# A change to a kernel

A Trainium2 kernel in raw Bass. Each change is traced through the code before it is run; then its result is given, and at the end why.

## The inputs

From the reference program:

~~~python
D_MODEL = 1024
BATCH = 1
SEQ = 256
DEPTH = 2
DEC_BATCH = 8
DEC_SEQ = 1
PAST_LEN = 2048
PAGE_SIZE = 128
POOL_WIDTH = D_MODEL // 2
LRU_WIDTH = D_MODEL - POOL_WIDTH
MIX_WIDTH = POOL_WIDTH + LRU_WIDTH
IN_WIDTH = POOL_WIDTH + 2 * LRU_WIDTH
POOL_WINDOWS = (2, 4, 8, 16)
N_POOL_GROUPS = len(POOL_WINDOWS)
POOL_GROUP_DIM = POOL_WIDTH // N_POOL_GROUPS
POOL_BUF = max(POOL_WINDOWS) - 1
N_LRU_HEADS = 8
LRU_HEAD_DIM = LRU_WIDTH // N_LRU_HEADS
CONV_WIDTH = 4
LRU_C = 8.0
D_FF = 128 * int(round(8 * D_MODEL / 3 / 128))
N_MOD = 9
ALPHA = (2 * DEPTH) ** 0.25
BETA = (8 * DEPTH) ** -0.25
LN_EPS = 1e-5
kernel_name = "hybrid_pool_rglru_macaron_deepnorm_step"
_drawn_inputs = setup_inputs
def setup_inputs(seed: int = 0) -> dict:
    key = jax.random.key(seed)
    ks = jax.random.split(key, 32)
    f32 = jnp.float32
    n = lambda k, s, sc: jax.random.normal(k, s, f32) * sc
    u = jax.random.uniform(ks[20], (DEPTH, LRU_WIDTH), f32, 0.9, 0.999)
    s = u ** (1.0 / LRU_C)
    lam = jnp.log(s) - jnp.log1p(-s)
    return {
        "x_prompt": n(ks[0], (BATCH, SEQ, D_MODEL), 1.0),
        "x_sample": n(ks[1], (DEC_BATCH, DEC_SEQ, D_MODEL), 1.0),
        "state_pool": n(ks[2], (DEPTH, DEC_BATCH, POOL_BUF, POOL_WIDTH), 1.0),
        "state_conv": n(ks[3], (DEPTH, DEC_BATCH, CONV_WIDTH - 1, LRU_WIDTH), 1.0),
        "state_rglru": n(ks[4], (DEPTH, DEC_BATCH, LRU_WIDTH), 0.5),
        "c_prompt": n(ks[5], (BATCH, D_MODEL), 1.0),
        "c_sample": n(ks[6], (DEC_BATCH, D_MODEL), 1.0),
        "w_ada": n(ks[7], (DEPTH, D_MODEL, N_MOD * D_MODEL), 0.1 * D_MODEL ** -0.5),
        "b_ada": n(ks[8], (DEPTH, N_MOD * D_MODEL), 0.01),
        "ffn1_wgu": n(ks[9], (DEPTH, D_MODEL, 2 * D_FF), D_MODEL ** -0.5),
        "ffn1_wdown": n(ks[10], (DEPTH, D_FF, D_MODEL), BETA * D_FF ** -0.5),
        "w_in": n(ks[11], (DEPTH, D_MODEL, IN_WIDTH), D_MODEL ** -0.5),
        "w_out": n(ks[12], (DEPTH, MIX_WIDTH, D_MODEL), BETA * MIX_WIDTH ** -0.5),
        "w_pool": n(ks[13], (DEPTH, N_POOL_GROUPS, POOL_GROUP_DIM, POOL_GROUP_DIM), POOL_GROUP_DIM ** -0.5),
        "pool_scale": 1.0 + n(ks[14], (DEPTH, POOL_WIDTH), 0.1),
        "conv_w": n(ks[15], (DEPTH, CONV_WIDTH, LRU_WIDTH), CONV_WIDTH ** -0.5),
        "conv_b": n(ks[16], (DEPTH, LRU_WIDTH), 0.01),
        "w_rg_a": n(ks[17], (DEPTH, N_LRU_HEADS, LRU_HEAD_DIM, LRU_HEAD_DIM), LRU_HEAD_DIM ** -0.5),
        "b_rg_a": n(ks[18], (DEPTH, LRU_WIDTH), 0.01),
        "w_rg_x": n(ks[19], (DEPTH, N_LRU_HEADS, LRU_HEAD_DIM, LRU_HEAD_DIM), LRU_HEAD_DIM ** -0.5),
        "b_rg_x": n(ks[21], (DEPTH, LRU_WIDTH), 0.01),
        "lru_lambda": lam,
        "ffn2_wgu": n(ks[22], (DEPTH, D_MODEL, 2 * D_FF), D_MODEL ** -0.5),
        "ffn2_wdown": n(ks[23], (DEPTH, D_FF, D_MODEL), BETA * D_FF ** -0.5),
        "ln_g": 1.0 + n(ks[24], (DEPTH, 3, D_MODEL), 0.02),
        "ln_b": n(ks[25], (DEPTH, 3, D_MODEL), 0.02),
    }
def setup_inputs(seed=0):
    import zlib
    import numpy as np
    out = dict(_drawn_inputs(seed))
    spreads = {}
    factors = {'b_rg_a': 26.194, 'b_rg_x': 8.0}
    for name, (base, spread) in spreads.items():
        noise = np.random.default_rng([zlib.crc32(name.encode()), seed]).standard_normal(out[name].shape)
        drawn = base * np.exp(spread * noise) if base else spread * noise
        out[name] = __import__('jax').numpy.asarray(drawn.astype(out[name].dtype))
    for name, factor in factors.items():
        out[name] = (out[name] * factor).astype(out[name].dtype)
    return out
~~~

## The kernel

This version passes the check below. Parts that the changes do not touch are left out, as marked.

~~~python
from contextlib import ExitStack
import concourse.bass as bass
from concourse import mybir
from concourse.alu_op_type import AluOpType as ALU
ACT = mybir.ActivationFunctionType
F32 = mybir.dt.float32
F32R = mybir.dt.float32r
AX_X = mybir.AxisListType.X
P = 128
SLOTS = 3
ADA_SLOTS = 4
WINDOWS = (2, 4, 8, 16)
class Own:
    def __init__(self, eng, sem):
        self.eng, self.sem, self.n = eng, sem, 0
    def did(self, ins):
        ins.then_inc(self.sem, 1)
        self.n += 1
    def wait(self):
        self.eng.wait_ge(self.sem, self.n)
# ... lines 21 to 23 left out
def trunk(nc: bass.Bass, x_prompt, x_sample, state_pool, state_conv, state_rglru, c_prompt, c_sample,
# ... lines 25 to 27 left out
    DEPTH, D, _ = w_in.shape
    TP = x_prompt.shape[1]
    B = x_sample.shape[0]
    T = TP + B
    DT = D // P
    FT = ffn1_wdown.shape[1] // P
    WT = pool_scale.shape[1] // P
    BUF = state_pool.shape[2]
    CW = conv_w.shape[1]
    NMOD = w_ada.shape[2] // D
    HD = w_rg_a.shape[2]
    C = 1 + B
# ... lines 40 to 43 left out
    UP_UNITS, DOWN_UNITS, IN_UNITS, OUT_UNITS = FT, 12, 6, 6
    UNITS = 2 * (UP_UNITS + DOWN_UNITS) + IN_UNITS + OUT_UNITS
    UP = (0, UP_UNITS + DOWN_UNITS + IN_UNITS + OUT_UNITS)
    DOWN = (UP[0] + UP_UNITS, UP[1] + UP_UNITS)
    IN = DOWN[0] + DOWN_UNITS
    OUT = IN + IN_UNITS
    ALL_UNITS = DEPTH * UNITS
# ... lines 51 to 57 left out
        return 16 * P
    S1, SC1, G1, S2, SC2, G2, S3, SC3, G3 = range(NMOD)
# ... lines 60 to 82 stand in the diff
    with ExitStack() as ctx:
        def sb(name, shape, dt=F32, c=ctx):
            return c.enter_context(nc.sbuf_tensor(name, shape, dt))
        def sem(name):
            return ctx.enter_context(nc.semaphore(name))
# ... lines 88 to 90 left out
        ada_raw = sb("ada_raw", [P, ADA_SLOTS, DT // 2, D // 2])
        x = sb("x", [P, DT, T])
        z = sb("z", [P, DT, T])
        with ExitStack() as c0:
            m_hi = sb("m_hi", [P, DT, T], F32R, c0)
        sqs = sb("sqs", [P, DT, T])
        m_lo = sb("m_lo", [P, DT, T], F32R)
# ... lines 98 to 112 left out
            sq = sb("sq", [P, DT, T], c=c3)
# ... lines 114 to 130 left out
        part = sb("part", [P, HALVES, P])
        coef = sb("coef", [P, 2, DT, C])
        spare = sb("spare", [P, 1])
        mod = sb("mod", [P, NMOD, DT, C])
        cT = sb("cT", [P, DT, 32])
# ... lines 136 to 141 stand in the diff
        s_rows = sb("s_rows", [P, WT * P])
        pT = sb("pT", [P, DEPTH, NMOD * DT + 6 * DT])
        qT = sb("qT", [P, DEPTH, 9 * WT])
# ... lines 145 to 150 left out
        wp = sb("wp", [P, WT, P])
        wg = sb("wg", [P, 2, WT, P])
        bank = [ctx.enter_context(nc.psum_tensor(f"bank{i}", [P, 512], F32)) for i in range(8)]
        MEAN, VAR = 4, 5
        ROWS = 2
        GATES = ((0, 0, 4), (0, 1, 5), (1, 0, 0), (1, 1, 1), (0, 2, 2), (0, 3, 3), (1, 2, 0), (1, 3, 1))
        def bias_mod(l):
            return pT[:, l, 0:NMOD * DT].rearrange("p (v m) -> p v m", v=NMOD)
# ... lines 159 to 166 left out
        PSC, CB, BA, BX, LAM = 0, 5, 6, 7, 8
# ... lines 168 to 170 left out
        param_landed = [sem(f"param_landed{l}") for l in range(DEPTH)]
        w_landed = [sem(f"w_landed{i}") for i in range(SLOTS)]
        ada_landed = [sem(f"ada_landed{i}") for i in range(ADA_SLOTS)]
# ... lines 174 to 178 left out
        units_done = sem("units_done")
# ... lines 180 to 183 left out
        ada_used = sem("ada_used")
        hi_split = sem("hi_split")
        gate_done = sem("gate_done")
# ... lines 187 to 198 stand in the diff
        first_sum = sem("first_sum")
# ... lines 200 to 208 left out
        rstd_ready = sem("rstd_ready")
# ... lines 210 to 216 stand in the diff
        gates_read = sem("gates_read")
# ... lines 218 to 229 left out
        rows_ready = sem("rows_ready")
# ... lines 231 to 236 stand in the diff
        fin_copied = sem("fin_copied")
# ... lines 238 to 246 left out
        def ready(eng, g):
            eng.wait_ge(lo_split, g + 1)
        block = ctx.enter_context(nc.Block())
        @block.sync
        def _(sync):
            def load_unit(g):
                l, u, slot = g // UNITS, g % UNITS, g % SLOTS
                if g >= SLOTS:
                    ready(sync, g - SLOTS)
                if u < DOWN[0] or UP[1] <= u < DOWN[1]:
                    f = int(u >= UP[1])
                    half = raw[:, slot].rearrange("p (h k c) -> p h k c", h=2, c=P)
                    for h in range(2):
                        sync.dma_start(half[:, h], gu_view[f][l, h, u - UP[f]]).then_inc(w_landed[slot], 16)
                elif u < IN or u >= DOWN[1]:
                    f = int(u >= DOWN[1])
                    pair, third = divmod(u - DOWN[f], 3)
                    dst = raw[:, slot].rearrange("p (k c) -> p k c", c=2 * P)
                    for a, b in ((0, 4), (4, 7)):
                        sync.dma_start(dst[:, a:b], down_view[f][l, third, pair, :, a:b])\
                            .then_inc(w_landed[slot], 16)
                elif u < OUT:
                    dst = raw[:, slot].rearrange("p (k c) -> p k c", c=2 * P)
                    for k in (0, 4):
                        sync.dma_start(dst[:, k:k + 4], in_view[l, u - IN, :, k:k + 4]).then_inc(w_landed[slot], 16)
                else:
                    m, n, kh = OUT_PLAN[u - OUT]
                    dst = raw[:, slot, 0:4 * n * P].rearrange("p (k c) -> p k c", c=n * P)
                    for k in (0, 2):
                        sync.dma_start(dst[:, k:k + 2],
                                       out_view[l, :, 4 * kh + k:4 * kh + k + 2, m * P:(m + n) * P])\
# ... lines 278 to 291 stand in the diff
            y_view = y_prompt.rearrange("o (a p) d -> p (o a) d", p=P)
            sync.wait_ge(fin_read, 2)
            sync.dma_start(y_view[:, :, 0:D // 2], x_rows[:, :, 0:D // 2]).then_inc(y_stored, 16)
            sync.wait_ge(fin_copied, 2)
            sync.dma_start(y_view[:, :, D // 2:D], x_rows[:, :, D // 2:D]).then_inc(y_stored, 16)
# ... lines 297 to 300 left out
        def _(pool):
            pool.memset(ident[:], 0.0).then_inc(consts, 1)
            pool.memset(mean_w[:], 1.0 / D).then_inc(consts, 1)
            pool.memset(shift_w[:], 1.0 / (4 * P)).then_inc(consts, 1)
            pool.memset(cT[:], 0.0).then_inc(consts, 1)
            pool.memset(eps[:], EPS).then_inc(consts, 1)
            pool.memset(wg[:], 0.0).then_inc(consts, 1)
# ... lines 308 to 313 left out
            pool.affine_select(out=ident[:], in_=ident[:], compare_op=ALU.not_equal, fill=1.0, base=0,
# ... lines 315 to 343 stand in the diff
            def finish_x(l, i):
# ... lines 345 to 347 left out
                for m in range(DT):
                    pool.wait_ge(less_mean, n * DT + m + 1)
                    pool.tensor_tensor(x[:, m], z[:, m], rstd[:], ALU.mult).then_inc(x_scaled, 1)
                    pool.wait_ge(x_scaled, n * DT + m + 1)
                    pool.tensor_scalar(x[:, m], x[:, m], ln_g_of(l, i)[:, m:m + 1], ln_b_of(l, i)[:, m:m + 1],
                                       ALU.mult, ALU.add).then_inc(x_ready, 1)
# ... lines 354 to 369 left out
            pool.wait_ge(stored, DEPTH * 2 * 16)
            pool.wait_ge(rows_stored, DEPTH * 6 * 16)
        N_CONSTS = 7 + WT + sum(w - 1 for w in WINDOWS)
        @block.tensor
        def _(pe):
            def transpose_rows(out, rows):
                return pe.transpose(out, rows, ident[0:rows.shape[0], 0:rows.shape[0]])
            pe.wait_ge(consts, N_CONSTS)
            pe.wait_ge(c_silu, 1)
            for m in range(DT):
                t = transpose_rows(bank[0][:, m * C:(m + 1) * C], c_rows[:, m * P:(m + 1) * P])
            t.then_inc(init_out, 1)
            pe.wait_ge(x_landed, 32)
# ... lines 383 to 393 stand in the diff
                mm = pe.matmul(out, lo, r_hi, start=False, stop=stop)
                if stop and done is not None:
                    mm.then_inc(done, 1)
                return mm
            def weight(slot, i):
                return w_hi[:, slot, i * P:(i + 1) * P], w_lo[:, slot, i * P:(i + 1) * P]
            def stat(out, w, src, start, stop):
# ... lines 401 to 411 stand in the diff
                        pe.wait_ge(ada_landed[c], (a + 1) * 16)
                    for g in range(4):
                        mm = pe.matmul(b[32 * g:32 * g + 32, 0:P], cT[:, k, :],
                                       ada_raw[:, c, k % 4, g * P:(g + 1) * P], start=k == 0, stop=k == DT - 1,
                                       tile_position=(0, 32 * g))
# ... lines 417 to 429 stand in the diff
            def beside(g):
                if g in FIRST_HALF:
                    ada_part(FIRST_HALF[g], 0)
# ... lines 433 to 436 left out
            def keep_warm(b, n):
                for _ in range(n):
                    pe.matmul(b[:, 0:P], ident[:], ident[:], start=True, stop=True)
            def prepare(l, b0, b1):
                for m in range(WT):
# ... lines 442 to 463 stand in the diff
                    if n >= 3:
                        pe.wait_ge(gate_read, turn - 2)
                    for k in range(DT):
                        product(bank[b][:, 0:T], *weight(g % SLOTS, k), m_hi[:, k], m_lo[:, k],
                                k == 0, k == DT - 1, gate_done)
                    if n >= 3:
                        pe.wait_ge(up_read, turn - 2)
# ... lines 471 to 480 stand in the diff
                h0_turn = (2 * l + f) * FT
# ... lines 482 to 532 left out
            def turn_rows(l):
                for i, (src, end) in enumerate(((up, BUF + T), (ul, CW - 1 + T), (hs, T))):
                    for m in range(WT):
                        mm = pe.matmul(bank[ROWS][32 * i:32 * i + 32, m * P:(m + 1) * P],
                                       src[:, m, end - 32:end], ident[:], start=True, stop=True,
                                       tile_position=(0, 32 * i))
                mm.then_inc(rows_out, 1)
            def mixer(l, vector):
                g0 = l * UNITS + IN
                ready(pe, g0)
                ready(pe, g0 + 1)
                for k in range(DT):
                    pe.wait_ge(m_ready, l * MODS + DT + k + 1)
                    for u in range(2):
                        for i in range(2):
                            mm = product(bank[2 * u + i][:, 0:T], *weight((g0 + u) % SLOTS, 2 * k + i),
                                         m_hi[:, k], m_lo[:, k], k == 0, k == DT - 1,
                                         units_done if i else None)
                ada_turns(vector)
# ... lines 552 to 558 stand in the diff
                            if i >= 6:
# ... lines 560 to 566 left out
                    for i in range(2):
                        for k in range(DT):
                            mm = product(bank[2 * (u % 3) + i][:, 0:T], *weight((g0 + u) % SLOTS, 2 * k + i),
                                         m_hi[:, k], m_lo[:, k], k == 0, k == DT - 1)
                    mm.then_inc(units_done, 1)
# ... lines 572 to 576 left out
                gap = vector + 1
# ... lines 578 to 580 left out
                g0 = l * UNITS + OUT
                pe.wait_ge(ypool_done, l * WT + WT)
                pe.wait_ge(gates_read, l * 2 + 2)
                for i, (m0, w, kh) in enumerate(OUT_PLAN):
                    ready(pe, g0 + i)
# ... lines 586 to 592 stand in the diff
                        for k in range(4):
                            mm = product(bank[m0 + m][:, 0:T], *weight((g0 + i) % SLOTS, k * w + m),
                                         m_hi[:, 4 * kh + k], m_lo[:, 4 * kh + k],
                                         kh == 0 and k == 0, kh == 1 and k == 3)
# ... lines 597 to 613 stand in the diff
                vector = l * NMOD + (S3, SC3)[l]
                ada_part(vector, 0)
# ... lines 616 to 619 left out
                    keep_warm(bank[6], 12)
# ... lines 621 to 635 stand in the diff
                    c = (2 * (m % 2) + a) * P
                    t = pe.transpose(bank[m // 2][:, c:c + P], x[:, m, a * P:(a + 1) * P], ident[:])
# ... lines 638 to 640 left out
        def _(act):
            act.dma_start(c_rows[0:1, :], c_prompt).then_inc(c_landed, 16)
            act.dma_start(c_rows[1:C, :], c_sample).then_inc(c_landed, 16)
# ... lines 644 to 655 left out
            def ada_copy(a, h):
                act.wait_ge(ada_used, a * CHUNKS + 2 * h + 2)
                act.activation(part[:, h], bank[ADA_BANK[a][h]][:, 0:P], ACT.Copy).then_inc(part_ready, 1)
            def ada_copies(a):
                ada_copy(a, 0)
                ada_copy(a, 1)
# ... lines 662 to 666 left out
            def square(out, src, ready, count):
                act.wait_ge(ready, count)
                act.activation(out, src, ACT.Square).then_inc(squared, 1)
            def deviation(n):
                act.wait_ge(var_ready, n // 3 * 2 + n % 3 // 2 + 1)
                act.activation(rstd[:], rstd[:], ACT.Sqrt, bias=eps[:]).then_inc(std_ready, 1)
# ... lines 673 to 675 left out
            def high(l, i):
                n = 3 * l + i - 1
                first = (l * 3 + i) * DT
                for m in range(DT):
                    act.wait_ge(scaled, n * DT + m + 1)
# ... lines 681 to 704 stand in the diff
                    if n:
                        split(g + 2)
                    beside(g - 1)
                    act.wait_ge(gate_done, turn + 1)
                    act.activation(gate_act[:], bank[2 * (n % 3)][:, 0:T], ACT.Silu).then_inc(gate_read, 1)
                    act.wait_ge(up_read, turn + 1)
                    act.activation(h_hi[:, n], h_full[:], ACT.Copy).then_inc(h_hi_done, 1)
# ... lines 712 to 730 left out
            def mixer(l, vector):
# ... lines 732 to 779 left out
                act.activation(m_hi[:, WT:], z[:, WT:], ACT.Copy).then_inc(m_hi_done, 1)
# ... lines 781 to 788 left out
                act.activation(s_rows[0:96], bank[ROWS][0:96, :], ACT.Copy).then_inc(rows_ready, 1)
                if l:
# ... lines 791 to 803 stand in the diff
                down_phase(l, 0)
                split(l * UNITS + IN + 2)
# ... lines 806 to 816 left out
            for m in range(DT):
                act.wait_ge(scaled, 5 * DT + m + 1)
                act.activation(x[:, m], x[:, m], ACT.Identity, bias=ln_b_of(1, 2)[:, m:m + 1]).then_inc(final_x, 1)
# ... lines 820 to 825 left out
        def _(dve):
            own = Own(dve, vector_steps)
            dve.wait_ge(consts, N_CONSTS)
# ... lines 829 to 835 stand in the diff
                if g >= ALL_UNITS:
                    return
                n = width(g)
# ... lines 839 to 860 stand in the diff
                    finish_vector(FIRST_HALF[g - 2])
            def coefficients(l, i):
# ... lines 863 to 869 stand in the diff
                own.did(dve.tensor_tensor(coef[:, 1], coef[:, 1], mod[:, shift], ALU.add))
# ... lines 871 to 889 stand in the diff
            def residual(tiles, gate, base, done):
                own.wait()
# ... lines 892 to 895 left out
                own.wait()
                for m, b in tiles:
                    dve.tensor_tensor(z[:, m, TP:T], stmp[:, m], base[:, m, TP:T], ALU.add).then_inc(done, 1)
# ... lines 899 to 905 left out
            def normalise(l, i, late):
                n = l * 3 + i
                ln, lm = (l, i + 1) if i < 2 else (l + 1, 0)
                first = highs(ln, lm)
# ... lines 910 to 912 left out
                def full(m):
                    dve.scalar_tensor_tensor(sq[:, m, 0:TP], z[:, m, 0:TP], coef[:, 0, m, 0:1], rstd[:, 0:TP],
                                             ALU.mult, ALU.mult).then_inc(scaled, 1)
                def low(m):
                    dve.wait_ge(m_hi_done, first + (m + 2 if m else 1))
# ... lines 918 to 920 left out
                full(0)
                own.then(dve.tensor_tensor(samples, z[:, :, TP:T], rstd[:, TP:T].unsqueeze(1).broadcast_to([P, DT, B]),
# ... lines 923 to 929 stand in the diff
                   .then_inc(m_ready, 1)
                full(1)
                for m in range(2, DT):
# ... lines 933 to 936 left out
                    low(m - 1).then_inc(m_ready, 1)
                low(DT - 1).then_inc(m_ready, 1)
            def negative_lambda(l):
                own.did(dve.tensor_scalar(sp[:, 2], q_of(l, LAM), -1.0, None, ALU.mult))
                own.wait()
                dve.tensor_tensor(sp[:, 3], sp[:, 2], q_of(l, LAM), ALU.min).then_inc(lam_ready, 1)
                dve.wait_ge(lam_ready, l + 1)
            def softplus(l):
# ... lines 945 to 952 left out
                for d in (15, 13, 11, 9, 7, 5, 3):
                    own.then(dve.scalar_tensor_tensor(p, p, 1.0 / d, z2, ALU.add, ALU.mult))
                own.then(dve.scalar_tensor_tensor(p, p, 1.0, zz, ALU.add, ALU.mult))
# ... lines 956 to 967 stand in the diff
                for m in range(WT):
                    own.did(dve.tensor_copy(uls[:, l, m, :, 0:CW - 1],
                                            turned[:, m, 0:B * (CW - 1)].rearrange("p (b t) -> p b t", b=B)))
                dve.tensor_copy(h0[:, l], turned[:, :, 24:24 + B]).then_inc(prep_read, 1)
                for m in range(WT):
                    o = dve.tensor_copy(us[:, l, m, :, 0:BUF],
                                        b0[:, m * B * BUF:(m + 1) * B * BUF].rearrange("p (b t) -> p b t", b=B))
                    if m < WT - 1:
                        own.did(o)
                    else:
                        o.then_inc(prep_read, 1)
            def up_phase(l, f):
                for n in range(UP_UNITS):
                    g, turn = l * UNITS + UP[f] + n, (2 * l + f) * FT + n
                    if n:
                        split(g + 2)
# ... lines 984 to 992 stand in the diff
                    dve.tensor_tensor(h_full[:], gate_act[:], bank[2 * (n % 3) + 1][:, 0:T], ALU.mult)\
                       .then_inc(up_read, 1)
                    dve.wait_ge(h_hi_done, turn + 1)
                    dve.tensor_tensor(h_lo[:, n], h_full[:], h_hi[:, n].bitcast(F32), ALU.subtract)\
                       .then_inc(h_ready, 1)
# ... lines 998 to 1053 left out
            def mixer(l, vector):
# ... lines 1055 to 1167 left out
                for m in (2, 3, 4, 5, 6, 7):
                    if m in (4, 7):
                        dve.wait_ge(units_done, g0 + (5 if m == 4 else 6))
# ... lines 1171 to 1174 left out
                    if m < 5:
                        dve.wait_ge(evicted, n * DT + m + 1)
                        own.wait()
# ... lines 1178 to 1181 left out
                    dve.tensor_tensor(z[:, a:a + 2], z[:, a:a + 2], wide(bank[MEAN][:, 0:T], 2), ALU.subtract)\
                       .then_inc(less_mean, 2)
# ... lines 1184 to 1206 stand in the diff
                down_phase(l, 0)
# ... lines 1208 to 1261 left out
~~~

## The check

Each version is built for the chip and then run in the instruction-level simulator with its race detector on. The run must end, and the outputs must be finite and agree with the reference within bounds. A version can fail by a data race, a semaphore race, a deadlock, NaN or inf, wrong values, a read of memory that it has not written, or a refusal by the build. The simulator fills memory that was never written with NaN and refuses most reads of bytes that still belong to an earlier tile. The race detector takes semaphore waits and drains, with what follows from them, as order. Queue order serves between TensorE's matmuls and transposes, except in the row-tile case below; on another engine it does not order a compute instruction's write after an earlier compute instruction's read, whatever the distance. It also counts as data races, when nothing orders them, two engines on one PSUM bank and 32-partition quadrant, reads included; two matmuls from different row tiles of one tiling mode into one bank and quadrant; and two Pool instructions in which different Q7 cores both read or both write the same 16 partitions, the cores being counted from each operand's start partition. A wait on an engine's compute instruction covers its earlier compute instructions. Most reads of SBUF or PSUM bytes last written under another tensor's name are refused, padding included.

## Change 1, to the kernel above

~~~diff
--- before.py
+++ after.py
@@ -60,23 +60,26 @@
     CHUNKS = 4
     HALVES = 2
     VECTORS = DEPTH * NMOD
-    AFTER = {2: (7, 1), 3: (14, 1), 4: (20, 1), 5: (26, 1), 6: (32, 0), 7: (38, 0), 8: (52, 1), 9: (60, 1),
+    AFTER = {2: (9, 1), 3: (15, 1), 4: (20, 1), 5: (26, 1), 6: (32, 0), 7: (38, 0), 8: (53, 1), 9: (60, 1),
              10: (68, 1), 11: (77, 0), 12: (85, 1), 13: (92, 1), 14: (98, 1), 15: (104, 1), 16: (110, 0),
              17: (122, 0)}
     FIRST_HALF = {AFTER[a][0]: a for a in AFTER if AFTER[a][1]}
-    ADA_BANK = {a: (6, 7, 6, 6) for a in range(VECTORS)}
-    ADA_BANK[0], ADA_BANK[1] = (6, 7, 3, 3), (6, 7, 6, 5)
-    ADA_BANK[17] = (0, 1, 6, 6)
-    LOAD_BEHIND = {2: (4, 5)}
+    ADA_BANK = {a: (6, 7, 6) for a in range(2, VECTORS)}
+    ADA_BANK[17] = (0, 1, 6)
+    LOAD_BEHIND = {2: (5, 6)}
     for a in range(3, VECTORS):
         first, apart = AFTER[a - 1]
         LOAD_BEHIND[a] = (first + 6, first + 6 + apart)
+    LOAD_BEHIND[8], LOAD_BEHIND[17] = (47, 48), (115, 116)
     BEHIND = {}
     for a, units in LOAD_BEHIND.items():
         for h, u in enumerate(units):
             BEHIND.setdefault(u, []).append((a, h))
-    N_PARAM = 17
-    N_ROWS = 12
+    SLICE = 2 * P
+    SLICES = D // SLICE
+    N_BIAS = 3
+    N_ROWS = 9
+    N_HEADS = 5
     STATS = 3 * DEPTH
     MODS = 3 * DT + 2
     HIGHS = 3 * (DT + 1) + 2
@@ -136,6 +139,7 @@
         ident = sb("ident", [P, P])
         mean_w = sb("mean_w", [P, P])
         shift_w = sb("shift_w", [P, P])
+        sum_w = sb("sum_w", [P, 32])
         eps = sb("eps", [P, 1])
         stmp = sb("stmp", [P, DT, B])
         inv_head = sb("inv_head", [P, WT, 16])
@@ -187,12 +191,16 @@
         h_hi_done = sem("h_hi_done")
         h_ready = sem("h_ready")
         scaled = sem("scaled")
-        m_full = sem("m_full")
         m_hi_done = sem("m_hi_done")
         m_ready = sem("m_ready")
         part_ready = sem("part_ready")
         mod_out = sem("mod_out")
-        half_out = sem("half_out")
+        slice_part = sem("slice_part")
+        slice_out = sem("slice_out")
+        slice_read = sem("slice_read")
+        bias_out = sem("bias_out")
+        bias_landed = sem("bias_landed")
+        heads_landed = sem("heads_landed")
         mod_read = sem("mod_read")
         prep_out = sem("prep_out")
         prep_read = sem("prep_read")
@@ -210,7 +218,6 @@
         less_mean = sem("less_mean")
         x_scaled = sem("x_scaled")
         x_ready = sem("x_ready")
-        coef_ready = sem("coef_ready")
         sample_full = sem("sample_full")
         up_copied = sem("up_copied")
         ul_copied = sem("ul_copied")
@@ -231,6 +238,7 @@
         c_silu = sem("c_silu")
         init_out = sem("init_out")
         init_read = sem("init_read")
+        init_read_act = sem("init_read_act")
         final_x = sem("final_x")
         fin_out = sem("fin_out")
         fin_read = sem("fin_read")
@@ -278,14 +286,21 @@
                             .then_inc(w_landed[slot], 16)
             def load_ada(a, chunks):
                 for c in chunks:
-                    if a:
-                        sync.wait_ge(ada_used, (a - 1) * CHUNKS + c + 1)
+                    sync.wait_ge(ada_used, (a - 1) * CHUNKS + c + 1)
                     sync.dma_start(ada_raw[:, c], ada_view[a // NMOD, a % NMOD, c // 2, c % 2])\
                         .then_inc(ada_landed[c], 16)
-            load_ada(0, range(CHUNKS))
-            load_unit(0)
-            load_ada(1, range(CHUNKS))
-            for g in range(1, ALL_UNITS):
+            def load_slice(i):
+                c, first = i % ADA_SLOTS, i % 2 * D + i // 2 * SLICE
+                if i >= ADA_SLOTS:
+                    sync.wait_ge(ada_used, i - ADA_SLOTS + 1)
+                sync.dma_start(ada_raw[:, c].rearrange("p k d -> p (k d)").rearrange("p (k d) -> p k d", d=SLICE),
+                               w_ada[0].rearrange("(k p) d -> p k d", p=P)[:, :, first:first + SLICE])\
+                    .then_inc(ada_landed[c], 16)
+            for i in range(2 * SLICES):
+                load_slice(i)
+                if i in (1, 3):
+                    load_unit(i // 2)
+            for g in range(2, ALL_UNITS):
                 load_unit(g)
                 for a, h in BEHIND.get(g, ()):
                     load_ada(a, (2 * h, 2 * h + 1))
@@ -315,29 +330,35 @@
                                pattern=[[-1, P]], channel_multiplier=1).then_inc(consts, 1)
             def load(l, dst, src):
                 pool.dma_start(dst, src).then_inc(param_landed[l], 16)
+            lw = lambda a, l: a[l].rearrange("(r c) -> r c", c=P)
+            nb, nl = NMOD * DT, 3 * DT
+            def load_bias(l):
+                for dst, src in ((p_rows[l][0:nb, :], lw(b_ada, l)),
+                                 (p_rows[l][nb:nb + nl, :], ln_g[l].rearrange("i (r c) -> (i r) c", c=P)),
+                                 (p_rows[l][nb + nl:nb + 2 * nl, :], ln_b[l].rearrange("i (r c) -> (i r) c", c=P))):
+                    pool.dma_start(dst, src).then_inc(bias_landed, 16)
             def load_rows(l):
-                lw = lambda a: a[l].rearrange("(r c) -> r c", c=P)
-                nb, nl = NMOD * DT, 3 * DT
-                load(l, p_rows[l][0:nb, :], lw(b_ada))
-                load(l, p_rows[l][nb:nb + nl, :], ln_g[l].rearrange("i (r c) -> (i r) c", c=P))
-                load(l, p_rows[l][nb + nl:nb + 2 * nl, :], ln_b[l].rearrange("i (r c) -> (i r) c", c=P))
-                load(l, q_rows[l][0:WT, :], lw(pool_scale))
+                load(l, q_rows[l][0:WT, :], lw(pool_scale, l))
                 load(l, q_rows[l][WT:5 * WT, :], conv_w[l].rearrange("k (r c) -> (k r) c", c=P))
                 for i, a in ((5, conv_b), (6, b_rg_a), (7, b_rg_x), (8, lru_lambda)):
-                    load(l, q_rows[l][i * WT:(i + 1) * WT, :], lw(a))
+                    load(l, q_rows[l][i * WT:(i + 1) * WT, :], lw(a, l))
                 load(l, st_rows[l][0:B * BUF, :], state_pool[l].rearrange("b t d -> (b t) d"))
                 load(l, r_rows[l][0:B * (CW - 1), :], state_conv[l].rearrange("b t d -> (b t) d"))
                 load(l, r_rows[l][24:24 + B, :], state_rglru[l])
             def load_heads(l):
-                load(l, wp[:], w_pool[l].rearrange("g c d -> c g d"))
+                pool.dma_start(wp[:], w_pool[l].rearrange("g c d -> c g d")).then_inc(heads_landed, 16)
                 for k, a in enumerate((w_rg_a, w_rg_x)):
                     for e in range(2):
                         heads = a[l].rearrange("(m e) i j -> e i m j", e=2)[e]
-                        load(l, wg[HD * e:HD * (e + 1), k, :, HD * e:HD * (e + 1)], heads)
+                        pool.dma_start(wg[HD * e:HD * (e + 1), k, :, HD * e:HD * (e + 1)], heads)\
+                            .then_inc(heads_landed, 16)
+            load_bias(0)
+            ready(pool, 1)
             load_rows(0)
+            load_bias(1)
+            load_rows(1)
+            ready(pool, 5)
             load_heads(0)
-            ready(pool, 3)
-            load_rows(1)
             for l in range(DEPTH):
                 pool.dma_start(pool_sample[l, :, 0:BUF - 1], state_pool[l, :, 1:BUF]).then_inc(stored, 16)
                 pool.dma_start(conv_sample[l, :, 0:CW - 2], state_conv[l, :, 1:CW - 1]).then_inc(stored, 16)
@@ -383,11 +404,15 @@
             for m in range(DT):
                 b = bank[1 + m % 4]
                 if m >= 4:
-                    pe.wait_ge(init_read, m - 2)
+                    if m % 2:
+                        pe.wait_ge(init_read_act, (m - 3) // 2)
+                    else:
+                        pe.wait_ge(init_read, (m - 4) // 2 + 2)
                 for a in range(TP // P):
                     transpose_rows(b[:, a * P:(a + 1) * P], x_rows[:, a, m * P:(m + 1) * P])
                 transpose_rows(b[:, TP:T], xs_rows[:, m * P:(m + 1) * P]).then_inc(init_out, 1)
-            pe.wait_ge(init_read, 1 + DT)
+            pe.wait_ge(bias_landed, N_BIAS * 16)
+            transpose_rows(bank[5][:, 0:120], p_rows[0][0:120, :]).then_inc(bias_out, 1)
             def product(out, hi, lo, r_hi, r_lo, start, stop, done=None):
                 pe.matmul(out, hi, r_hi, start=start, stop=False)
                 pe.matmul(out, hi, r_lo, start=False, stop=False)
@@ -401,11 +426,12 @@
                 return pe.matmul(out[:, 0:T], w[:], src, start=start, stop=stop)
             def ada_part(a, h):
                 b = bank[ADA_BANK[a][h]]
-                if a == 3:
+                if a == 2:
                     pe.wait_ge(prep_read, 4)
-                if a > 1:
-                    pe.wait_ge(mod_read, a)
-                    pe.wait_ge(part_ready, a * HALVES + h - 1)
+                    pe.wait_ge(slice_read, 2 * SLICES)
+                else:
+                    pe.wait_ge(mod_read, a - 2)
+                    pe.wait_ge(part_ready, (a - 3) * HALVES + h + 1)
                 for k in range(DT):
                     c = 2 * h + k // 4
                     if k % 4 == 0:
@@ -417,13 +443,11 @@
                     if k % 4 == 3:
                         mm.then_inc(ada_used, 1)
             def ada_turn(a, h):
-                pe.wait_ge(part_ready, a * HALVES + h + 1)
-                b = bank[ADA_BANK[a][2 + h]]
+                pe.wait_ge(part_ready, (a - 2) * HALVES + h + 1)
+                b = bank[ADA_BANK[a][2]]
                 mm = pe.transpose(b[:, (h + 1) * P:(h + 2) * P], part[:, h], ident[:])
                 if h:
                     mm.then_inc(mod_out, 1)
-                elif a == 1:
-                    mm.then_inc(half_out, 1)
             def ada_turns(a):
                 ada_turn(a, 0)
                 ada_turn(a, 1)
@@ -442,22 +466,59 @@
                     transpose_rows(b0[:, m * 120:(m + 1) * 120], st_rows[l][0:B * BUF, m * P:(m + 1) * P])
                 for m in range(WT):
                     transpose_rows(b1[:, m * 32:(m + 1) * 32], r_rows[l][:, m * P:(m + 1) * P])
-                transpose_rows(b1[:, 128:248], p_rows[l][0:120, :])
+                if l:
+                    transpose_rows(b1[:, 128:248], p_rows[l][0:120, :])
                 transpose_rows(b1[:, 248:284], q_rows[l][0:36, :]).then_inc(prep_out, 1)
-            def up_phase(l, f, together, vector):
+            def products(l, f, k):
                 g0 = l * UNITS + UP[f]
-                for j in range(together):
-                    ready(pe, g0 + j)
-                for k in range(DT):
-                    pe.wait_ge(m_ready, l * MODS + f * (DT + 2 + DT) + k + 1)
-                    for j in range(together):
-                        product(bank[2 * j][:, 0:T], *weight((g0 + j) % SLOTS, k), m_hi[:, k], m_lo[:, k],
-                                k == 0, k == DT - 1, gate_done)
-                        product(bank[2 * j + 1][:, 0:T], *weight((g0 + j) % SLOTS, DT + k), m_hi[:, k], m_lo[:, k],
-                                k == 0, k == DT - 1, units_done)
+                pe.wait_ge(m_ready, l * MODS + f * (DT + 2 + DT) + k + 1)
+                for j in range(2):
+                    product(bank[2 * j][:, 0:T], *weight((g0 + j) % SLOTS, k), m_hi[:, k], m_lo[:, k],
+                            k == 0, k == DT - 1, gate_done)
+                    product(bank[2 * j + 1][:, 0:T], *weight((g0 + j) % SLOTS, DT + k), m_hi[:, k], m_lo[:, k],
+                            k == 0, k == DT - 1, units_done)
+            def slices(q):
+                for i in (2 * q, 2 * q + 1):
+                    b, src = bank[6 + i % 2], ada_raw[:, i % ADA_SLOTS].rearrange("p k d -> p (k d)")
+                    pe.wait_ge(ada_landed[i % ADA_SLOTS], (i // ADA_SLOTS + 1) * 16)
+                    if i >= 2:
+                        pe.wait_ge(slice_read, i - 1)
+                    for k in range(DT):
+                        g = k % 4
+                        mm = pe.matmul(b[32 * g:32 * g + 32, 0:SLICE], cT[:, k, :],
+                                       src[:, k * SLICE:(k + 1) * SLICE], start=k < 4, stop=k >= 4,
+                                       tile_position=(0, 32 * g))
+                    mm.then_inc(ada_used, 1)
+                for i in (2 * q, 2 * q + 1):
+                    pe.wait_ge(slice_part, i + 1)
+                    for j in range(2):
+                        mm = pe.matmul(bank[6 + i % 2][:, SLICE + 32 * j:SLICE + 32 * j + 32], part[:, j],
+                                       sum_w[:], start=True, stop=True)
+                    mm.then_inc(slice_out, 1)
+            def first_units():
+                slices(0)
+                pe.wait_ge(init_read, 1 + DT // 2)
+                pe.wait_ge(init_read_act, DT // 2)
+                ready(pe, 0)
+                for q in range(1, SLICES):
+                    slices(q)
+                    if q == 1:
+                        ready(pe, 1)
+                    products(0, 0, 2 * q - 2)
+                    products(0, 0, 2 * q - 1)
+                products(0, 0, DT - 2)
+                products(0, 0, DT - 1)
+            def up_phase(l, f, vector):
+                g0 = l * UNITS + UP[f]
+                if l == 0 and f == 0:
+                    first_units()
+                else:
+                    ready(pe, g0 + 1)
+                    for k in range(DT):
+                        products(l, f, k)
                 if vector is not None:
                     ada_turns(vector)
-                for n in range(together, UP_UNITS):
+                for n in range(2, UP_UNITS):
                     g, turn = g0 + n, (2 * l + f) * FT + n
                     b = 2 * (n % 3)
                     ready(pe, g)
@@ -471,10 +532,14 @@
                     for k in range(DT):
                         product(bank[b + 1][:, 0:T], *weight(g % SLOTS, DT + k), m_hi[:, k], m_lo[:, k],
                                 k == 0, k == DT - 1, units_done)
-                    if l == 0 and f == 0 and n == 11:
-                        pe.wait_ge(param_landed[1], N_ROWS * 16)
-                        pe.wait_ge(mod_read, 3)
-                        prepare(1, bank[6], bank[7])
+                    if l == 0 and f == 0 and n in (5, 7):
+                        pe.wait_ge(param_landed[n // 7], N_ROWS * 16)
+                        if n == 5:
+                            pe.wait_ge(slice_read, 2 * SLICES)
+                        else:
+                            pe.wait_ge(prep_read, 2)
+                            pe.wait_ge(bias_landed, DEPTH * N_BIAS * 16)
+                        prepare(n // 7, bank[6], bank[7])
                     beside(g)
             def down_phase(l, f):
                 n = l * 3 + 2 * f
@@ -552,7 +617,7 @@
                 for u in range(2, IN_UNITS):
                     if u == 5:
                         pe.wait_ge(gates_read, l * 2 + 1)
-                        pe.wait_ge(param_landed[l], N_PARAM * 16)
+                        pe.wait_ge(heads_landed, (l + 1) * N_HEADS * 16)
                         for i, (kind, m, b) in enumerate(GATES):
                             if i in (0, 4):
                                 pe.wait_ge(xc_ready, l * 2 + i // 4 + 1)
@@ -586,7 +651,7 @@
                     if i == 1 and l == 0:
                         ada_turns(gap)
                     if i == 2 and l == 0:
-                        pe.wait_ge(mod_read, gap + 1)
+                        pe.wait_ge(mod_read, gap - 1)
                     if i % 3 == 0:
                         pe.wait_ge(m_ready, l * MODS + 2 * DT + kh + 1)
                     for m in range(w):
@@ -597,17 +662,7 @@
                         if kh and m < w - 1:
                             mm.then_inc(tile_done, 1)
                     mm.then_inc(units_done, 1)
-            ada_part(0, 0)
-            ada_part(0, 1)
-            ada_turns(0)
-            ada_part(1, 0)
-            pe.wait_ge(param_landed[0], N_PARAM * 16)
-            prepare(0, bank[0], bank[1])
-            ada_turn(1, 0)
-            ada_part(1, 1)
-            ada_turn(1, 1)
-            pe.wait_ge(prep_read, 2)
-            up_phase(0, 0, 1, None)
+            up_phase(0, 0, None)
             for l in range(DEPTH):
                 down_phase(l, 0)
                 ffn_stats(l, 0)
@@ -621,15 +676,15 @@
                 else:
                     ada_part(17, 0)
                     ada_part(17, 1)
-                    pe.wait_ge(part_ready, VECTORS * HALVES)
+                    pe.wait_ge(part_ready, (VECTORS - 2) * HALVES)
                 pe.wait_ge(rows_ready, l + 1)
-                up_phase(l, 1, 2, 17 if l else None)
+                up_phase(l, 1, 17 if l else None)
                 down_phase(l, 1)
                 ffn_stats(l, 1)
                 if l == 0:
                     ada_part(11, 0)
                     ada_part(11, 1)
-                    up_phase(1, 0, 2, 11)
+                    up_phase(1, 0, 11)
             for m in range(DT):
                 pe.wait_ge(final_x, m + 1)
                 for a in range(TP // P):
@@ -681,24 +736,18 @@
                     act.activation(m_hi[:, m, 0:TP], sq[:, m, 0:TP], ACT.Identity, bias=coef[:, 1, m, 0:1])\
                        .then_inc(m_hi_done, 1)
                     if m == 0:
-                        act.wait_ge(sample_full, n + 3)
+                        act.wait_ge(sample_full, n + 1 + SLICES)
                         act.activation(m_hi[:, :, TP:T], sq[:, :, TP:T], ACT.Copy).then_inc(m_hi_done, 1)
-            def first_input(piece, m0, n):
-                def full(m):
-                    act.activation(sq[:, m, 0:TP], x[:, m, 0:TP], ACT.Identity, scale=coef[:, 0, m, 0:1],
-                                   bias=coef[:, 1, m, 0:1]).then_inc(m_full, 1)
-                def high_part(m):
-                    act.wait_ge(m_full, m + 1)
+            def slice_copy(i):
+                act.wait_ge(ada_used, i + 1)
+                if i:
+                    act.wait_ge(slice_out, i)
+                act.activation(part[:].rearrange("p h d -> p (h d)"), bank[6 + i % 2][:, 0:SLICE], ACT.Copy)\
+                   .then_inc(slice_part, 1)
+            def slice_high(q):
+                act.wait_ge(sample_full, q + 1)
+                for m in (2 * q, 2 * q + 1):
                     act.activation(m_hi[:, m], sq[:, m], ACT.Copy).then_inc(m_hi_done, 1)
-                act.wait_ge(coef_ready, piece + 1)
-                full(m0)
-                act.wait_ge(sample_full, piece + 1)
-                high_part(m0)
-                full(m0 + 1)
-                for m in range(m0 + 2, m0 + n):
-                    full(m)
-                    high_part(m - 1)
-                high_part(m0 + n - 1)
             def up_phase(l, f):
                 for n in range(UP_UNITS):
                     g, turn = l * UNITS + UP[f] + n, (2 * l + f) * FT + n
@@ -791,13 +840,21 @@
                     ada_copies(17)
                 act.wait_ge(var_out, l * 3 + 2)
                 act.activation(rstd[:], bank[VAR][:, 0:T], ACT.Sqrt, bias=eps[:]).then_inc(std_ready, 1)
-            ada_copies(0)
+            for m in range(1, DT, 2):
+                act.wait_ge(init_out, 2 + m)
+                act.activation(x[:, m], bank[1 + m % 4][:, 0:T], ACT.Copy).then_inc(init_read_act, 1)
+            slice_copy(0)
+            slice_copy(1)
             split(0)
-            ada_copy(1, 0)
-            first_input(0, 0, 4)
-            ada_copy(1, 1)
-            first_input(1, 4, 4)
+            slice_high(0)
+            slice_copy(2)
+            slice_copy(3)
             split(1)
+            slice_high(1)
+            for q in range(2, SLICES):
+                slice_copy(2 * q)
+                slice_copy(2 * q + 1)
+                slice_high(q)
             split(2)
             up_phase(0, 0)
             for l in range(DEPTH):
@@ -829,7 +886,9 @@
             dve.wait_ge(init_out, 1)
             dve.tensor_copy(cT[:, :, 0:C], bank[0][:, 0:DT * C].rearrange("p (m c) -> p m c", c=C))\
                .then_inc(init_read, 1)
-            for m in range(DT):
+            own.did(dve.tensor_reduce(sum_w[:], ident[:].rearrange("p (g c) -> p c g", g=4), AX_X, ALU.add))
+            own.wait()
+            for m in range(0, DT, 2):
                 dve.wait_ge(init_out, 2 + m)
                 dve.tensor_copy(x[:, m], bank[1 + m % 4][:, 0:T]).then_inc(init_read, 1)
             def split(g):
@@ -839,22 +898,15 @@
                 dve.wait_ge(hi_split, g + 1)
                 dve.tensor_tensor(w_lo[:, g % SLOTS, 0:n], raw[:, g % SLOTS, 0:n],
                                   w_hi[:, g % SLOTS, 0:n].bitcast(F32), ALU.subtract).then_inc(lo_split, 1)
-            def half_turned(a, h):
-                return bank[ADA_BANK[a][2 + h]][:, (h + 1) * P:(h + 2) * P]\
-                    .rearrange("p (m c) -> p m c", c=32)[:, :, 0:C]
-            def bias(a, m0, n):
-                return bias_mod(a // NMOD)[:, a % NMOD, m0:m0 + n].unsqueeze(2).broadcast_to([P, n, C])
             def finish_vector(a):
-                v = a % NMOD
-                dve.wait_ge(mod_out, a + 1)
-                if a == 1:
-                    dve.tensor_tensor(mod[:, v, 4:8], half_turned(a, 1), bias(a, 4, 4), ALU.add).then_inc(mod_read, 1)
-                else:
-                    both = bank[ADA_BANK[a][2]][:, P:3 * P].rearrange("p (m c) -> p m c", c=32)[:, :, 0:C]
-                    dve.tensor_tensor(mod[:, v], both, bias(a, 0, DT), ALU.add).then_inc(mod_read, 1)
+                l, v = a // NMOD, a % NMOD
+                dve.wait_ge(mod_out, a - 1)
+                turned = bank[ADA_BANK[a][2]][:, P:3 * P].rearrange("p (m c) -> p m c", c=32)[:, :, 0:C]
+                dve.tensor_tensor(mod[:, v], turned, bias_mod(l)[:, v].unsqueeze(2).broadcast_to([P, DT, C]),
+                                  ALU.add).then_inc(mod_read, 1)
                 if v in (G1, G2, G3):
                     factor = (1.0 if v == G2 else 0.5) / ALPHA
-                    dve.wait_ge(mod_read, a + 1)
+                    dve.wait_ge(mod_read, a - 1)
                     own.did(dve.tensor_scalar(mod[:, v], mod[:, v], factor, factor, ALU.mult, ALU.add))
             def beside(g):
                 if g - 2 in FIRST_HALF:
@@ -863,7 +915,7 @@
                 shift, scale = ((S1, SC1), (S2, SC2), (S3, SC3))[i]
                 norm = (l, i - 1) if i else (l - 1, 2)
                 g, b = (a.unsqueeze(2).broadcast_to([P, DT, C]) for a in (ln_g_of(*norm), ln_b_of(*norm)))
-                dve.wait_ge(mod_read, l * NMOD + scale + 1)
+                dve.wait_ge(mod_read, l * NMOD + scale - 1)
                 own.wait()
                 own.did(dve.tensor_tensor(coef[:, 0], mod[:, scale], g, ALU.mult))
                 own.then(dve.tensor_tensor(coef[:, 1], mod[:, scale], b, ALU.mult))
@@ -871,19 +923,24 @@
             def highs(l, i):
                 before = {0: 0, 1: DT + 1, 2: 2 * (DT + 1) + 2, 3: 2 * (DT + 1)}[i]
                 return l * HIGHS + before - (1 if l + i else 0)
-            def first_coefficients(m0, n):
-                t = slice(m0, m0 + n)
-                own.wait()
-                own.did(dve.tensor_copy(coef[:, 1, t], mod[:, S1, t]))
-                dve.tensor_copy(coef[:, 0, t], mod[:, SC1, t]).then_inc(coef_ready, 1)
-            def first_samples(piece, m0, n):
-                t = slice(m0, m0 + n)
-                dve.wait_ge(coef_ready, piece + 1)
+            def slice_input(q):
+                t = slice(2 * q, 2 * q + 2)
+                for i, v in ((2 * q, S1), (2 * q + 1, SC1)):
+                    turned = bank[6 + i % 2][:, SLICE:SLICE + 64].rearrange("p (m c) -> p m c", c=32)[:, :, 0:C]
+                    dve.wait_ge(slice_out, i + 1)
+                    dve.tensor_tensor(coef[:, 1 - v, t], turned,
+                                      bias_mod(0)[:, v, t].unsqueeze(2).broadcast_to([P, 2, C]), ALU.add)\
+                       .then_inc(slice_read, 1)
+                dve.wait_ge(slice_read, 2 * q + 2)
+                dve.wait_ge(init_read_act, DT // 2)
+                for m in (2 * q, 2 * q + 1):
+                    own.did(dve.tensor_scalar(sq[:, m, 0:TP], x[:, m, 0:TP], coef[:, 0, m, 0:1], coef[:, 1, m, 0:1],
+                                              ALU.mult, ALU.add))
                 own.then(dve.tensor_tensor(sq[:, t, TP:T], x[:, t, TP:T], coef[:, 0, t, 1:C], ALU.mult))
                 dve.tensor_tensor(sq[:, t, TP:T], sq[:, t, TP:T], coef[:, 1, t, 1:C], ALU.add)\
                    .then_inc(sample_full, 1)
-            def first_lows(m0, n):
-                for m in range(m0, m0 + n):
+            def slice_low(q):
+                for m in (2 * q, 2 * q + 1):
                     dve.wait_ge(m_hi_done, m + 1)
                     dve.tensor_tensor(m_lo[:, m], sq[:, m], m_hi[:, m].bitcast(F32), ALU.subtract)\
                        .then_inc(m_ready, 1)
@@ -923,7 +980,7 @@
                                            ALU.mult))
                 own.then(dve.tensor_tensor(samples, samples, coef[:, 0, :, 1:C], ALU.mult))
                 dve.tensor_tensor(samples, samples, coef[:, 1, :, 1:C], ALU.add).then_inc(sample_full, 1)
-                dve.wait_ge(sample_full, n + 3)
+                dve.wait_ge(sample_full, n + 1 + SLICES)
                 own.did(low(0))
                 dve.wait_ge(m_hi_done, first + 2)
                 dve.tensor_tensor(m_lo[:, :, TP:T], samples, m_hi[:, :, TP:T].bitcast(F32), ALU.subtract)\
@@ -956,12 +1013,15 @@
                 own.then(dve.scalar_tensor_tensor(p, p, 2.0, sp[:, 2], ALU.mult, ALU.add))
                 own.did(dve.tensor_scalar(c8, p, LRU_C, None, ALU.mult))
                 own.did(dve.tensor_scalar(nc8, p, -LRU_C, None, ALU.mult))
-            def take_parameters(l, b0, b1):
-                dve.wait_ge(prep_out, l + 1)
-                own.did(dve.tensor_copy(pT[:, l], b1[:, 128:248]))
+            def take_bias(l, turned):
+                own.did(dve.tensor_copy(pT[:, l], turned))
                 own.wait()
                 scales = bias_mod(l)[:, SC1::SC2 - SC1]
                 own.did(dve.tensor_scalar(scales, scales, 1.0, None, ALU.add))
+            def take_parameters(l, b1):
+                dve.wait_ge(prep_out, l + 1)
+                if l:
+                    take_bias(l, b1[:, 128:248])
                 own.did(dve.tensor_copy(qT[:, l], b1[:, 248:284]))
             def take_states(l, b0, b1):
                 turned = b1[:, 0:WT * 32].rearrange("p (m r) -> p m r", r=32)
@@ -984,9 +1044,9 @@
                     beside(g - 1)
                     if l and n == 3:
                         finish_vector(17 if f else 11)
-                    if (l, f, n) == (0, 0, 12):
-                        take_parameters(1, bank[6], bank[7])
-                        take_states(1, bank[6], bank[7])
+                    if (l, f) == (0, 0) and n in (6, 8):
+                        take_parameters(n // 8, bank[7])
+                        take_states(n // 8, bank[6], bank[7])
                     dve.wait_ge(units_done, g + 1)
                     dve.wait_ge(gate_read, turn + 1)
                     dve.wait_ge(h_ready, turn)
@@ -1184,23 +1244,18 @@
                 coefficients(l, 2)
                 split(g0 + 7)
                 dve.wait_ge(less_mean, (n + 1) * DT)
+            dve.wait_ge(bias_out, 1)
+            take_bias(0, bank[5][:, 0:120])
+            own.wait()
+            slice_input(0)
             split(0)
-            take_parameters(0, bank[0], bank[1])
-            own.wait()
-            finish_vector(0)
-            dve.wait_ge(half_out, 1)
-            own.did(dve.tensor_tensor(mod[:, SC1, 0:4], half_turned(1, 0), bias(1, 0, 4), ALU.add))
-            dve.wait_ge(mod_read, 1)
-            first_coefficients(0, 4)
-            first_samples(0, 0, 4)
-            take_states(0, bank[0], bank[1])
-            first_lows(0, 4)
-            finish_vector(1)
-            dve.wait_ge(mod_read, 2)
-            first_coefficients(4, 4)
-            first_samples(1, 4, 4)
-            first_lows(4, 4)
+            slice_low(0)
+            slice_input(1)
             split(1)
+            slice_low(1)
+            for q in range(2, SLICES):
+                slice_input(q)
+                slice_low(q)
             split(2)
             up_phase(0, 0)
             for l in range(DEPTH):
~~~

### Trace

1. Hunks in order.
 - Constants: AFTER, ADA_BANK (a>=2), LOAD_BEHIND; SLICE=256, SLICES=4; N_BIAS=3, N_ROWS=9, N_HEADS=5.
 - New tensor `sum_w` [P,32]; new semaphores for slices, bias, heads and `init_read_act`; `m_full`, `half_out`, `coef_ready` removed.
 - Sync: eight `load_slice` loads replace vectors 0 and 1.
 - Pool: `load_bias`, later `load_rows`, later `load_heads`.
 - PE: x transposes wait on two readers; p_rows[0] goes to bank 5; `slices`, `first_units`; `prepare` moves to n=5 and n=7; counts shift by two vectors.
 - ACT: odd x tiles, `slice_copy`, `slice_high`.
 - DVE: `sum_w`, even x tiles, `slice_input`, `slice_low`, `take_bias`.

2. Does ada_raw accounting stay whole? One slot has 4*512=2048 elements, and a slice has 8*256=2048. Slice i uses slot i%4 and loads after `ada_used` >= i-3, which means slice i-4 is consumed. Eight slices raise `ada_used` to 8, two old vectors' worth. Vector 2 chunk c waits for 5+c, the count of slice 4+c in that slot. PE waits (2+1)*16=48, after two slices gave 32. These agree.

3. Slice arithmetic. `first` is i%2*1024 + i//2*256, so i=5 reads v=1, columns 512:768. Four column tiles take k=g (start) and k=g+4 (stop), one quadrant each. A start clears only its own quadrant, so the four groups do not disturb each other. `sum_w[p,c]` is the sum over g of ident[p,32g+c], or 1 where p%32=c. `part[:, j]` as stationary operand gives out[d,c] = the sum of four partials. That is the full K=1024 product, transposed. No row tiles differ.

4. Is `sum_w` finished before PE reads it? `own.did`, then `own.wait()`, precede the copy of x[:,0], which makes `init_read` 2. PE at m=4 waits for (4-4)//2+2=2, before any slice. Ordered.

5. Banks 6 and 7 and `part`. Slice 2 writes bank 6 after `slice_read` >= 1 (DVE has read slice 0); ACT's read was covered by `slice_part` >= 1. PE writes the sum of slice 0 while ACT reads bank 7 at most. `slice_copy(i)` overwrites `part` after `slice_out` >= i. The last slice's sum matmuls precede vector 2's matmuls on PE, and `ada_copy(2,0)` waits for `ada_used` >= 8+2=10, so that WAR holds too.

6. x through two engines. m=5 reuses bank 2 after act count 1 (m=1). m=6 reuses bank 3 after `init_read` 3 (m=2). m=7 reuses bank 4 after act count 2 (m=3). m=4 is covered above. Products into banks 0 to 3 start after `init_read` 5 = 1+4 and act 4. DVE reads odd x tiles after `init_read_act` 4, which also implies all x transposes are complete before sq is written.

7. Could the start-up deadlock?
 - PE `slices(0)` needs ACT copies 0 and 1, the second issued after the previous sum.
 - DVE `slice_input(0)` then needs `slice_out` 2; split(0) needs ACT split(0) and unit 0, loaded behind slice 1.
 - PE `ready(pe, 0)` then opens. ACT `slice_high(0)` needs `sample_full` 1, already given.
 - q=1: slice 2 wants `slice_read` 1; ACT copies 2 and 3; DVE input 1; split(1) with unit 1 behind slice 3; `ready(pe, 1)` opens.
 - q=3: slice 6 wants `slice_read` 5, given by input 2. The last products want `m_ready` 7 and 8.
 - Sync at slice 7 wants `ada_used` 4, given in q=1 before unit 2 is needed. No cycle.

8. DVE input chain. Shift goes to coef[:,1], scale to coef[:,0]; `slice_read` >= 2q+2 orders the coefficients before use. Two tensor_scalars and the sample multiply precede `own.then`, then the add increments `sample_full`. ACT's wait on that covers all. The +1 on scales comes from `take_bias(0)` with `own.wait()` behind it. mod[S1] and mod[SC1] of layer 0 are no longer written, but `coefficients` for layer 0 reads only sets 2 and 3.

9. Counts. `sample_full` is 4 after start-up, and the first normalise waits 0+1+4=5; ACT uses the same value. `m_hi_done` and `m_ready` reach 8 as before. `finish_vector(2)`: `mod_out` 1, `mod_read` 1. coefficients(0,1): `mod_read` 3 for vectors 2 to 4. coefficients(1,0): 9 for vectors 2 to 10. The gap wait: 7-1=6, vectors 2 to 7. `ada_part(3,0)`: mod_read 1, part_ready 1; the end value is 32. All match.

10. Can `bias_landed` be met by wrong increments? PE waits for 48. `load_bias(1)` issues after lo_split >= 2, which needs DVE past `bias_out`, itself after that wait. Closed. `param_landed` counts nine DMAs (1+1+4+3). `heads_landed` counts five; where `load_heads(1)` is issued is left out.

11. Bank 5: DVE reads it in `take_bias(0)` before split(2); PE overwrites it at n=2 behind `ready`. Closed.

12. Moved `prepare`. n=5 picks layer 0 after `slice_read` 8; DVE reads at n=6; n=7 picks layer 1 after `prep_read` 2 and bias 96; DVE reads at n=8. split(8) is issued on DVE before the n=6 take, and PE n=5 needs only split(5). Vector 2 begins beside unit 9 with `prep_read` 4. For l=0, b1[:,128:248] is neither written nor read. Scopes of the row tensors are left out.

13. Load schedule. FT=21, UNITS=78. Vector 3 loads behind 15 and 16, used from 15; unit 16 needs only split(13). Vector 4 loads behind 21 and 22, used from 20; those units need splits 18 and 19, made at DVE n=16 and 17, before PE needs the data. Vector 8 loads at 47 and 48 for 53. Vector 9 loads at 59 and 60 for 60. Vector 17's first half loads at 115 and waits for vector 16's chunks, begun after unit 110. Load order stays increasing.

14. The operands are fp32 and legal: reduce SBUF to SBUF, ACT and DVE each with one PSUM input, 32-column outputs inside one bank. `sum_w` adds 128 bytes per partition.

15. Nothing found fails. The riskiest new access is the reuse of banks 6 and 7 and `part` by three engines, closed by `slice_read` >= i-1 and `slice_out` >= i. What remains is unseen aliasing of row tensors and left-out waits. The forecast is a pass.

Verdict before the run: it passes the check (chance of passing: 82 in 100).

### Result

The version passed the check. It also gave the right result on a Trainium2 chip.

## Why change 1 passed

A near version failed with a semaphore race:

~~~text
SemaphoreRace: PE (I-1390) waits for semaphore $102 param_landed0 >= 144, which can be met by Pool (I-710) (incremented it to 16), Pool (I-711) (incremented it to 32), Pool (I-712) (incremented it to 48), Pool (I-713) (incremented it to 64), Pool (I-714) (incremented it to 80), Pool (I-715) (incremented it to 96), Pool (I-716) (incremented it to 112), Pool (I-717) (incremented it to 128), Pool (I-718) (incremented it to 144) and also by Pool (I-715) (incremented it to 96), Pool (I-716) (incremented it to 112), Pool (I-717) (incremented it to 128), Pool (I-718) (incremented it to 144), Pool (I-732) (incremented it to 160), Pool (I-733) (incremented it to 176), Pool (I-734) (incremented it to  [cut]
~~~

From that version to this one:

~~~diff
--- before.py
+++ after.py
@@ -80,5 +80,5 @@
     N_BIAS = 3
     N_ROWS = 9
-    N_PARAM = N_ROWS + 5
+    N_HEADS = 5
     STATS = 3 * DEPTH
     MODS = 3 * DT + 2
@@ -201,4 +201,5 @@
         bias_out = sem("bias_out")
         bias_landed = sem("bias_landed")
+        heads_landed = sem("heads_landed")
         mod_read = sem("mod_read")
         prep_out = sem("prep_out")
@@ -346,9 +347,10 @@
                 load(l, r_rows[l][24:24 + B, :], state_rglru[l])
             def load_heads(l):
-                load(l, wp[:], w_pool[l].rearrange("g c d -> c g d"))
+                pool.dma_start(wp[:], w_pool[l].rearrange("g c d -> c g d")).then_inc(heads_landed, 16)
                 for k, a in enumerate((w_rg_a, w_rg_x)):
                     for e in range(2):
                         heads = a[l].rearrange("(m e) i j -> e i m j", e=2)[e]
-                        load(l, wg[HD * e:HD * (e + 1), k, :, HD * e:HD * (e + 1)], heads)
+                        pool.dma_start(wg[HD * e:HD * (e + 1), k, :, HD * e:HD * (e + 1)], heads)\
+                            .then_inc(heads_landed, 16)
             load_bias(0)
             ready(pool, 1)
@@ -616,5 +618,5 @@
                     if u == 5:
                         pe.wait_ge(gates_read, l * 2 + 1)
-                        pe.wait_ge(param_landed[l], N_PARAM * 16)
+                        pe.wait_ge(heads_landed, (l + 1) * N_HEADS * 16)
                         for i, (kind, m, b) in enumerate(GATES):
                             if i in (0, 4):
~~~

Apart from the three loads of `load_bias(0)`, layer 0's parameters arrive in two groups on the Pool queue: nine row loads, and five head loads issued after `ready(pool, 5)`. PE waits for the rows at n == 5, `pe.wait_ge(param_landed[n // 7], N_ROWS * 16)`, a wait for 144. DVE's `split(5)` belongs to n == 3, so `lo_split` can reach 6 and release the head loads before PE has met that wait. Nothing orders the two, and nothing orders the head loads after the rows' increments.

In the near version the head loads also incremented `param_landed[0]`. The message says so: 144 can be met by I-710 to I-718, nine increments, or by a mix with I-732 onward. I-732 is the tenth increment on that semaphore, so it is the first head load. The deciding rule is in the message and in the Trainium skill's DMA page: DMAs sharing a semaphore can fill its count before an earlier one has landed, so 144 would not prove that the rows had landed.

Here `.then_inc(heads_landed, 16)` leaves only nine increments on each `param_landed`. PE waits for the heads separately at `(l + 1) * N_HEADS * 16`. The kernel before the change used one semaphore for layer 0, but waited for all 17 loads, so no subset could meet it.

The two `load_bias` calls do share `bias_landed`. The second sits behind `ready(pool, 1)`, which needs DVE past `bias_out`, incremented only after PE's wait for 48.

The trace in hindsight. The forecast was right. Step 10 decided it: `bias_landed` is closed by order, and `param_landed` counts nine DMAs with the heads counted apart. It recorded those counts without saying that heads on `param_landed` would race, which is what the near version shows. Step 10 left the place of `load_heads(1)` open and step 12 the scopes of the row tensors, both on lines left out; the passing run settles both for the simulator, and the correct chip result shows no harm there.

To carry over. When a change splits one wait for all of a group of DMAs into an earlier wait for some of them, check that every later DMA on the same semaphore is ordered after that wait or after the increments it counts; otherwise give the later group its own semaphore.
